# A change to a kernel

A Trainium2 kernel in Tile. Each change is traced through the code before it is run; then its result is given, and at the end why.

## The inputs

From the reference program:

~~~python
D_MODEL = 1024
BATCH = 1
SEQ = 1024
DEPTH = 1
CHUNK = 64
D_MIX = D_MODEL
D_HGRN = D_MIX // 2
D_CONV = D_MIX - D_HGRN
HGRN_HEAD_DIM = 128
HGRN_HEADS = D_HGRN // HGRN_HEAD_DIM
CONV_WIDTH = 3
CONV_GROUPS = 8
EPS = 1e-6
IN_COLS = 4 * D_HGRN + 4 * D_CONV
kernel_name = "hgrn2_shortconv_parallel_hybrid"
_drawn_inputs = setup_inputs
def setup_inputs(seed: int = 0) -> dict:
    key = jax.random.key(seed)
    ks = jax.random.split(key, 9)
    f32 = jnp.float32
    x = jax.random.normal(ks[0], (BATCH, SEQ, D_MODEL), f32)
    norm_gain = 1.0 + 0.02 * jax.random.normal(ks[1], (DEPTH, D_MODEL), f32)
    w_in = jax.random.normal(ks[2], (DEPTH, D_MODEL, IN_COLS), f32) * D_MODEL ** -0.5
    lb_logits = 1.0 + 0.1 * jax.random.normal(ks[3], (DEPTH + 1, D_HGRN), f32)
    conv_w = jax.random.normal(ks[4], (DEPTH, CONV_WIDTH, D_CONV), f32) * CONV_WIDTH ** -0.5
    hgrn_norm_gain = 1.0 + 0.02 * jax.random.normal(ks[5], (DEPTH, D_HGRN), f32)
    conv_norm_gain = 1.0 + 0.02 * jax.random.normal(ks[6], (DEPTH, D_CONV), f32)
    w_out = jax.random.normal(ks[7], (DEPTH, D_MIX, D_MODEL), f32) * D_MIX ** -0.5
    final_norm_gain = 1.0 + 0.02 * jax.random.normal(ks[8], (D_MODEL,), f32)
    return {"x": x, "norm_gain": norm_gain, "w_in": w_in, "lb_logits": lb_logits,
            "conv_w": conv_w, "hgrn_norm_gain": hgrn_norm_gain,
            "conv_norm_gain": conv_norm_gain, "w_out": w_out,
            "final_norm_gain": final_norm_gain}
def setup_inputs(seed=0):
    import zlib
    import numpy as np
    out = dict(_drawn_inputs(seed))
    spreads = {}
    factors = {}
    for name, (base, spread) in spreads.items():
        noise = np.random.default_rng([zlib.crc32(name.encode()), seed]).standard_normal(out[name].shape)
        drawn = base * np.exp(spread * noise) if base else spread * noise
        out[name] = __import__('jax').numpy.asarray(drawn.astype(out[name].dtype))
    for name, factor in factors.items():
        out[name] = (out[name] * factor).astype(out[name].dtype)
    return out
~~~

## The kernel

This version passes the check below. Parts that the changes do not touch are left out, as marked.

~~~python
import heapq
from contextlib import ExitStack
import concourse.bass as bass
import concourse.tile as tile
from concourse import mybir
from concourse.masks import make_identity
from concourse._compat import with_exitstack
F32 = mybir.dt.float32
F32R = mybir.dt.float32r
I32 = mybir.dt.int32
AF = mybir.ActivationFunctionType
ALU = mybir.AluOpType
PSUM = bass.MemoryType.PSUM
P = 128
D = 1024
S = 1024
NK = D // P
NT = S // P
W = 512
NH = 4
CH = 64
# ... lines 22 to 59 stand in the diff
    dram = ctx.enter_context(tc.tile_pool(name="dram", bufs=2, space=bass.MemoryType.DRAM))
# ... lines 61 to 69 stand in the diff
        return psa.tile([P, W], F32, tag=f"ps{i}", name=name)
    def f32(ap):
        return ap.bitcast(F32)
    XH = const.tile([P, 7, 4, W], F32R, name="XH")
    XL = const.tile([P, 7, 4, W], F32R, name="XL")
    rst = const.tile([P, NT], F32, name="rst")
    vo = const.tile([P, NT, W], F32, name="vo")
    mb = const.tile([P, 4, S], F32, name="mb")
    col = const.tile([P, NCOL], F32, name="col")
    epsc = const.tile([P, 1], F32, name="epsc")
    ones = const.tile([P, 1], F32, name="ones")
    zeros = const.tile([P, 1], F32, name="zeros")
    ident = const.tile([P, P], F32, name="ident")
    pa = [bank_a(t, f"pv{t}") for t in range(4)]
    V.memset(zeros, 0.0)
    V.memset(epsc, EPS)
    V.memset(ones, 1.0)
    for _ in range(NWARM):
        T.matmul(pa[3][:, :P], zeros.to_broadcast([P, P]), zeros.to_broadcast([P, P]), start=True, stop=True)
    make_identity(nc, ident)
    x0 = {}
    def x_at(hf, k):
        return x0[k] if hf == 0 else mb[:, k % 4, (k // 4) * W:(k // 4 + 1) * W]
    def v_parts(hf, k):
# ... lines 94 to 102 stand in the diff
        else:
            hi = hip.tile([P, W], F32R, tag="hi", name=f"wvh{k}")
            lo = lop.tile([P, W], F32R, tag="lo", name=f"wvl{k}")
        raw = rawp.tile([P, W], F32, tag="raw", name=f"wv{k}")
        nc.sync.dma_start(raw, wv[k])
        split(hi, lo, raw)
        wvs[k] = hi, lo
    V_ORDER = [range(NK), [4, 5, 6, 7, 0, 1, 2, 3]]
    def load_x(hf, k):
        if hf == 0:
            x0[k] = t512(f"x0_{k}")
        at = x_at(hf, k)
        hi, lo = v_parts(hf, k)
        g = col[:, C_NG + k:C_NG + k + 1]
        nc.sync.dma_start(at, xT[k, :, hf * W:(hf + 1) * W])
        if hf == 0 and k == 0:
            nc.sync.dma_start(col, cols)
        A.activation(hi, at, AF.Copy, scale=g)
        V.scalar_tensor_tensor(lo, at, g, f32(hi), op0=ALU.mult, op1=ALU.subtract)
    ssx = const.tile([P, 2, 4], F32, name="ssx")
    ssy = const.tile([P, 4], F32, name="ssy")
    def row_sum(t):
        xr = vo[:, 2 * t:2 * t + 2, :]
        nc.sync.dma_start(xr, x[t * P:(t + 1) * P, :].rearrange("p (a c) -> p a c", c=W))
# ... lines 127 to 154 stand in the diff
        (h0, k0), (h1, k1), (h2, k2), op = SUMS[which]
        eng.tensor_tensor(x_at(h0, k + k0), x_at(h1, k + k1), x_at(h2, k + k2), op=op)
    def split_sum(which, k):
        h0, k0 = SUMS[which][0]
        split(XH[:, which, k, :], XL[:, which, k, :], x_at(h0, k + k0))
    def v_mms(hf, tiles, k):
        xh, xl = v_parts(hf, k)
        wh, wl = wvs[k]
        for t, p_ in enumerate(tiles):
            c = slice(t * P, (t + 1) * P)
# ... lines 165 to 191 stand in the diff
                    channel_multiplier=-1)
    bones = const.tile([P, 2], F32, name="bones")
    G.memset(bones, 0.0)
    G.memset(bones[0:64, 0:1], 1.0 / 64)
    G.memset(bones[64:128, 1:2], 1.0 / 64)
    NS = 3
# ... lines 198 to 203 stand in the diff
    V.tensor_tensor(lbt[:, 1], l0, lbt[:, 0], op=ALU.subtract)
    V.tensor_tensor(lbt[:, 2], l1, lbt[:, 0], op=ALU.subtract)
    ex = const.tile([P, 2, NH], F32, name="ex")
    A.activation(ex, lbt[:, 1:3], AF.Exp)
    V.tensor_tensor(lbt[:, 3], ex[:, 0], ex[:, 1], op=ALU.add)
    V.reciprocal(lbt[:, 3], lbt[:, 3])
    lb = const.tile([P, NH], F32, name="lb")
# ... lines 211 to 330 stand in the diff
            n_ = f"{h}_{pr}"
            kp, qp = gates[hf][0][:, a * P:(a + 1) * P], qhs[hf][:, a * P:(a + 1) * P]
            psc = psb.tile([P, 2, P], F32, tag="ps", name=f"psc{n_}")
# ... lines 334 to 342 stand in the diff
            qp = qhs[hf][:, a * P:(a + 1) * P]
            vp = vo[:, pr, h * P:(h + 1) * P]
            sc, state = scbuf[(h * NT + pr) % NS], states.get(pr)
            po = psb.tile([P, 2, P], F32, tag="ps", name=f"po{n_}")
            if pr < NT - 1:
                T.matmul(po[:, 1], kts[pr], vp, start=True, stop=True)
# ... lines 349 to 410 stand in the diff
            pss = psb.tile([P, 2, 4], F32, tag="ps", name=f"pss{nm}")
# ... lines 412 to 554 stand in the diff
    jobs = [(0, g) for g in groups] + [(1, [t]) for t in range(NT)]
    xres, r0, r1 = {}, {}, {}
    ssl = const.tile([P, 1], F32, name="ssl")
    def out_mms(ps, slots, n, ks, c0=0, c1=W):
        for k in ks:
            hi, lo = wo[n, k]
            wh, wl = hi[:, c0:c1], lo[:, c0:c1]
            for p_, t in zip(ps, slots):
                p_ = p_[:, c0:c1]
                c = slice(t % 4 * P, (t % 4 + 1) * P)
                xh, xl = mixed(XH, k, t // 4)[:, c], mixed(XL, k, t // 4)[:, c]
                pe.mm(p_, xh, wh, start=(k == OUT_ORDER[0]), stop=False)
                pe.mm(p_, xh, wl, start=False, stop=False)
                pe.mm(p_, xl, wh, start=False, stop=(k == OUT_ORDER[-1]))
    def residual(i):
        if i < len(jobs):
            n, g = jobs[i]
            for t in g:
                xres[n, t] = t512(f"xo{n}_{t}")
                nc.sync.dma_start(xres[n, t], x[t * P:(t + 1) * P, n * W:(n + 1) * W])
    residual(0)
    residual(1)
# ... lines 577 to 582 stand in the diff
            ps = []
# ... lines 584 to 598 stand in the diff
                    if n == 0:
                        r0[t] = vo[:, t, :]
                    else:
                        r1[t] = t512(f"r1_{t}")
                r = (r0 if n == 0 else r1)[t][:, c0:c1]
                V.tensor_tensor(r, po[:, c0:c1], xr[:, c0:c1], op=ALU.add)
                A.activation(xr[:, c0:c1], r, AF.Square, accum_out=ssr[:, n, t:t + 1] if c0 == 0 else ssl)
                if n == 0:
                    G.tensor_tensor(r, r, gf[0], op=ALU.mult)
                elif last:
                    V.tensor_tensor(r, r, gf[1][:, c0:c1], op=ALU.mult)
# ... lines 610 to 614 left out
        y0, y1 = t512(f"y0_{t}", "keep"), t512(f"y1_{t}", "keep")
        V.tensor_tensor(rc, ssr[:, 0, t:t + 1], ssr[:, 1, t:t + 1], op=ALU.add)
        if last:
            V.tensor_scalar(rc, rc, 1.0 / D, EPS, op0=ALU.mult, op1=ALU.add)
            A.activation(rc, ssl, AF.Sqrt, bias=rc, scale=1.0 / D)
            V.reciprocal(rc, rc)
            V.tensor_scalar(y0, r0[t], rc, None, op0=ALU.mult)
            nc.sync.dma_start(ot[:, :W], y0)
            A.activation(y1[:, :W // 2], r1[t][:, :W // 2], AF.Copy, scale=rc)
            V.tensor_scalar(y1[:, W // 2:], r1[t][:, W // 2:], rc, None, op0=ALU.mult)
            nc.sync.dma_start(ot[:, W:], y1)
        else:
            A.activation(rc, rc, AF.Sqrt, bias=epsc, scale=1.0 / D)
            V.reciprocal(rc, rc)
            V.scalar_tensor_tensor(y1, r1[t], rc, gf[1], op0=ALU.mult, op1=ALU.mult)
            A.activation(y0, r0[t], AF.Copy, scale=rc)
# ... lines 631 to 634 left out
def _pack(inputs):
# ... lines 636 to 649 left out
    lb = np.asarray(inputs["lb_logits"]).reshape(2, NH, P).transpose(2, 0, 1).reshape(P, 2 * NH)
    cw = np.asarray(inputs["conv_w"])[0].reshape(3, 4, P).transpose(2, 1, 0).reshape(P, 12)
# ... lines 652 to 676 left out
~~~

## The check

Each version is built for the chip and then run in the instruction-level simulator with its race detector on. The run must end, and the outputs must be finite and agree with the reference within bounds. A version can fail by a data race, a semaphore race, a deadlock, NaN or inf, wrong values, a read of memory that it has not written, or a refusal by the build. The simulator fills memory that was never written with NaN and refuses most reads of bytes that still belong to an earlier tile. Tile gives a tile its slot at its first write; tiles of one tag take their slots in the order in which the code first writes them, while other ready work may be reordered; a deadlock over slots is found when the kernel is built.

## Change 1, to the kernel above

~~~diff
--- before.py
+++ after.py
@@ -22,38 +22,50 @@
 EPS = 1e-6
 NWARM = 8
 STEP = 18
-NLAG = 30
-AHEAD = 200
-TLAG = 6
+LEAD = 5
+NHL = 6
 C_NG, C_HLB, C_CW, C_CG, C_HG = 0, 8, 16, 28, 32
 NCOL = 36
 A11, A12, A22, S1, S2, S3, S4 = range(7)
 OPERAND = {"M1": (A11, "B11"), "M2": (A12, "B21"), "M3": (S4, "B22"), "M4": (A22, "T4"), "M5": (S1, "T1"),
            "M6": (S2, "T2"), "M7": (S3, "T3")}
 ORDER = ["M1", "M5", "M2", "M6", "M3", "M4", "M7"]
-ORDER0 = ["M1", "M2", "M5", "M4", "M6", "M3", "M7"]
+PLAIN = ["P5", "P6", "P7", "P8", "P1", "P2", "P3", "P4"]
+OPERAND.update({"P1": (A11, "B11"), "P2": (A12, "B21"), "P3": (A11, "B12"), "P4": (A12, "B22"), "P5": (S3, "B11"),
+                "P6": (S4, "B21"), "P7": (S3, "B12"), "P8": (S4, "B22")})
 class Stream:
     def __init__(self, nc):
-        self.T, self.n, self.heap, self.seq = nc.tensor, 0, [], 0
+        self.T, self.n, self.heap, self.work, self.seq = nc.tensor, 0, [], [], 0
     def mm(self, *args, **kw):
         self.T.matmul(*args, **kw)
         self.n += 1
+        self.due()
         if self.heap and self.heap[0][0] <= self.n:
             heapq.heappop(self.heap)[2]()
+            self.due()
+    def due(self):
+        while self.work and self.work[0][0] <= self.n:
+            heapq.heappop(self.work)[2]()
     def later(self, delay, fn):
         heapq.heappush(self.heap, (self.n + delay, self.seq, fn))
         self.seq += 1
+    def at(self, delay, *fns):
+        for fn in fns:
+            heapq.heappush(self.work, (self.n + delay, self.seq, fn))
+            self.seq += 1
     def flush(self):
-        while self.heap:
-            heapq.heappop(self.heap)[2]()
+        while self.heap or self.work:
+            q = min((q for q in (self.work, self.heap) if q), key=lambda q: q[0][0])
+            self.n = max(self.n, q[0][0])
+            heapq.heappop(q)[2]()
 @with_exitstack
 def hybrid_block(ctx: ExitStack, tc: tile.TileContext, xT, x, wv, wpair, wout, cols, fgain, out):
     nc = tc.nc
     A, V, G, T = nc.scalar, nc.vector, nc.gpsimd, nc.tensor
     const = ctx.enter_context(tc.tile_pool(name="const", bufs=1))
-    hip = ctx.enter_context(tc.tile_pool(name="hip", bufs=6))
-    lop = ctx.enter_context(tc.tile_pool(name="lop", bufs=6))
-    rawp = ctx.enter_context(tc.tile_pool(name="rawp", bufs=4))
+    hip = ctx.enter_context(tc.tile_pool(name="hip", bufs=NHL))
+    lop = ctx.enter_context(tc.tile_pool(name="lop", bufs=NHL))
+    rawp = ctx.enter_context(tc.tile_pool(name="rawp", bufs=6))
     tmp = ctx.enter_context(tc.tile_pool(name="tmp", bufs=8))
     qk = ctx.enter_context(tc.tile_pool(name="qk", bufs=2))
     sm = ctx.enter_context(tc.tile_pool(name="sm", bufs=2))
@@ -61,9 +73,9 @@
     psa = ctx.enter_context(tc.tile_pool(name="psa", bufs=1, space=PSUM))
     psb = ctx.enter_context(tc.tile_pool(name="psb", bufs=2, space=PSUM))
     pst = ctx.enter_context(tc.tile_pool(name="pst", bufs=2, space=PSUM))
-    ctx.enter_context(tc.manual_schedule(engines={mybir.EngineType.PE, mybir.EngineType.SP}))
+    ctx.enter_context(tc.manual_schedule(engines={mybir.EngineType.PE, mybir.EngineType.SP, mybir.EngineType.Activation, mybir.EngineType.DVE, mybir.EngineType.Pool}))
     pe = Stream(nc)
-    BUFS = {"tmp": 8, "keep": 4, "cn": 3}
+    BUFS = {"tmp": 8, "keep": 3, "cn": 3}
     def t512(name, tag="tmp"):
         return tmp.tile([P, W], F32, tag=tag, name=name, bufs=BUFS[tag])
     def bank_a(i, name):
@@ -94,9 +106,9 @@
         b = ((S2, S1), (S3, S4))[hf][k // 4]
         return XH[:, b, k % 4, :], XL[:, b, k % 4, :]
     wvs = {}
-    def split(hi, lo, src, eng=V):
+    def split(hi, lo, src):
         A.copy(hi, src)
-        eng.tensor_tensor(lo, src, f32(hi), op=ALU.subtract)
+        V.tensor_tensor(lo, src, f32(hi), op=ALU.subtract)
     def load_wv(k):
         if k < 4:
             hi, lo = XH[:, A22, k, :], XL[:, A22, k, :]
@@ -127,28 +139,25 @@
         A.activation(xr, xr, AF.Square, accum_out=ssx[:, 0, t:t + 1])
     def half_row_sum(i):
         t, a = divmod(i, 2)
-        xr = t512(f"xr{i}", "keep" if i < 4 else "cn") if i < 7 else qk.tile([P, W], F32, tag="kh", name="xr7")
+        xr = t512(f"xr{i}", "keep" if i < 3 else "cn") if i < 6 else qk.tile([P, W], F32, tag="kh", name=f"xr{i}")
         nc.sync.dma_start(xr, x[(4 + t) * P:(5 + t) * P, a * W:(a + 1) * W])
         A.activation(xr, xr, AF.Square, accum_out=(ssy if a else ssx[:, 1])[:, t:t + 1])
     def stats(hf):
         r = rst[:, 4 * hf:4 * hf + 4]
-        with tc.high_priority(AHEAD):
-            if hf == 1:
-                V.tensor_tensor(ssx[:, 1], ssx[:, 1], ssy, op=ALU.add)
-            A.activation(r, ssx[:, hf], AF.Sqrt, bias=epsc, scale=1.0 / D)
-            V.reciprocal(r, r)
-    def normalise(hf):
-        pr = pst.tile([P, W], F32, tag="t", name=f"pr{hf}")
+        if hf == 1:
+            V.tensor_tensor(ssx[:, 1], ssx[:, 1], ssy, op=ALU.add)
+        A.activation(r, ssx[:, hf], AF.Sqrt, bias=epsc, scale=1.0 / D)
+        V.reciprocal(r, r)
+    prs = {}
+    def spread(hf):
+        prs[hf] = pst.tile([P, W], F32, tag="t", name=f"pr{hf}")
         for t in range(4):
-            T.transpose(pr[:, t * P:(t + 1) * P], rst[:, 4 * hf + t:4 * hf + t + 1].to_broadcast([P, P]), ident)
-        for k in (0, 4, 1, 5, 2, 6, 3, 7):
-            at = x_at(hf, k)
-            with tc.high_priority(AHEAD):
-                V.scalar_tensor_tensor(at, at, col[:, C_NG + k:C_NG + k + 1], pr, op0=ALU.mult, op1=ALU.mult)
-    def split_a(b, eng, ks=range(4)):
-        for k in ks:
-            at = x_at(*{A11: (0, k), A12: (0, k + 4), A22: (1, k + 4)}[b])
-            split(XH[:, b, k, :], XL[:, b, k, :], at, eng)
+            T.transpose(prs[hf][:, t * P:(t + 1) * P], rst[:, 4 * hf + t:4 * hf + t + 1].to_broadcast([P, P]), ident)
+    def normalise(hf, k):
+        at = x_at(hf, k)
+        V.scalar_tensor_tensor(at, at, col[:, C_NG + k:C_NG + k + 1], prs[hf], op0=ALU.mult, op1=ALU.mult)
+    def split_a(b, k, fn=split):
+        fn(XH[:, b, k, :], XL[:, b, k, :], x_at(*{A11: (0, k), A12: (0, k + 4), A22: (1, k + 4)}[b]))
     SUMS = {S3: ((0, 0), (0, 0), (1, 0), ALU.subtract), S1: ((1, 0), (1, 0), (1, 4), ALU.add),
             S2: ((1, 4), (1, 4), (0, 0), ALU.subtract), S4: ((0, 4), (0, 4), (1, 4), ALU.subtract)}
     def x_sum(which, k, eng):
@@ -165,27 +174,8 @@
             pe.mm(p_, xh[:, c], wh, start=(k == V_ORDER[hf][0]), stop=False)
             pe.mm(p_, xh[:, c], wl, start=False, stop=False)
             pe.mm(p_, xl[:, c], wh, start=False, stop=(k == V_ORDER[hf][-1]))
-    def v_out(hf, tiles):
-        for t, p_ in enumerate(tiles):
-            with tc.high_priority(AHEAD):
-                A.activation(vo[:, 4 * hf + t, :], p_, AF.Copy, scale=rst[:, 4 * hf + t:4 * hf + t + 1])
-    pe.later(7 * 12 + 6, lambda: normalise(0))
-    for k in range(NK):
-        load_wv(k)
-        load_x(0, k)
-        if 2 <= k < 6:
-            row_sum(k - 2)
-        if k == NK - 1:
-            stats(0)
-        v_mms(0, pa, k)
-    for i, k in enumerate(V_ORDER[1]):
-        load_x(1, k)
-        if 1 <= i < 5:
-            half_row_sum(2 * i - 2)
-            half_row_sum(2 * i - 1)
-    stats(1)
-    pe.later(24, lambda: normalise(1))
-    pb = [psb.tile([P, W], F32, tag="ps", name=f"pv{t}") for t in range(4, 6)]
+    def v_out(hf, t, p_):
+        A.activation(vo[:, 4 * hf + t, :], p_, AF.Copy, scale=rst[:, 4 * hf + t:4 * hf + t + 1])
     mask = const.tile([P, P], F32, name="mask")
     G.memset(mask, 1.0)
     G.affine_select(out=mask, in_=mask, pattern=[[1, P]], compare_op=ALU.is_ge, fill=0.0, base=0,
@@ -198,6 +188,20 @@
     scbuf = [const.tile([P, P], F32, name=f"sc{i}") for i in range(NS)]
     for s_ in scbuf:
         G.memset(s_, 0.0)
+    pe.later(7 * 12 + 6, lambda: spread(0))
+    for k in range(NK):
+        load_wv(k)
+        load_x(0, k)
+        if 2 <= k < 6:
+            row_sum(k - 2)
+        if k == 6:
+            stats(0)
+        if k == NK - 1:
+            load_x(1, V_ORDER[1][0])
+            load_x(1, V_ORDER[1][1])
+            half_row_sum(0)
+            half_row_sum(1)
+        v_mms(0, pa, k)
     lbt = const.tile([P, 4, NH], F32, name="lbt")
     l0, l1 = col[:, C_HLB:C_HLB + NH], col[:, C_HLB + NH:C_HLB + 2 * NH]
     V.tensor_tensor(lbt[:, 0], l0, l1, op=ALU.max)
@@ -211,120 +215,141 @@
     V.tensor_tensor(lb, ex[:, 0], lbt[:, 3], op=ALU.mult)
     oml = const.tile([P, NH], F32, name="oml")
     V.tensor_scalar(oml, lb, -1.0, 1.0, op0=ALU.mult, op1=ALU.add)
-    noml = const.tile([P, NH], F32, name="noml")
-    V.tensor_scalar(noml, oml, -1.0, None, op0=ALU.mult)
     npair = wpair.shape[0]
-    wops = {}
-    def prep(n):
-        b = {}
-        for name, i in (("b11", 0), ("b12", 1), ("b21", 3), ("b22", 2)):
-            b[name] = rawp.tile([P, W], F32, tag="raw", name=f"{name}_{n}")
-            nc.sync.dma_start(b[name], wpair[n, i])
-        ops = {}
-        def part(name, src):
-            hi = hip.tile([P, W], F32R, tag="hi", name=f"h{name}_{n}")
-            lo = lop.tile([P, W], F32R, tag="lo", name=f"l{name}_{n}")
-            split(hi, lo, src)
-            ops[name] = hi, lo
-        def diff(name, a, b_):
-            t = pst.tile([P, W], F32, tag="t", name=f"{name}_{n}")
-            V.tensor_tensor(t, a, b_, op=ALU.subtract)
-            return t
-        t = {}
-        def operand(name):
-            if name not in t:
-                t[name] = {
-                    "T1": lambda: diff("t1", b["b12"], b["b11"]),
-                    "T2": lambda: diff("t2", b["b22"], operand("T1")),
-                    "T3": lambda: diff("t3", b["b22"], b["b12"]),
-                    "T4": lambda: diff("t4", b["b21"], operand("T2")),
-                }.get(name, lambda: b[name.lower()])()
-            return t[name]
-        for step in ORDER0 if n == 0 else ORDER:
-            part(OPERAND[step][1], operand(OPERAND[step][1]))
-        wops[n] = ops
-    def product(ps, a, w, first):
+    products = [(0, m) for m in PLAIN] + [(n, m) for n in range(1, npair) for m in ORDER]
+    raws, sums, ops = {}, {}, {}
+    def fetch(n, *names):
+        for name in names:
+            raws.setdefault(n, {})[name] = rawp.tile([P, W], F32, tag="raw", name=f"{name}_{n}")
+            nc.sync.dma_start(raws[n][name], wpair[n, ("B11", "B12", "B22", "B21").index(name)])
+    def t_sum(n, name):
+        b = raws[n]
+        x, y = {"T1": ("B12", "B11"), "T2": ("B22", "T1"), "T3": ("B22", "B12"), "T4": ("B21", "T2")}[name]
+        sums[n, name] = pst.tile([P, W], F32, tag="t", name=f"{name}_{n}")
+        V.tensor_tensor(sums[n, name], b[x], b[y] if y in b else sums[n, y], op=ALU.subtract)
+    def split_w(g):
+        n, step = products[g]
+        name = OPERAND[step][1]
+        src = raws[n][name] if name in raws[n] else sums[n, name]
+        hi = hip.tile([P, W], F32R, tag="hi", name=f"h{name}_{n}")
+        lo = lop.tile([P, W], F32R, tag="lo", name=f"l{name}_{n}")
+        A.copy(hi, src)
+        pe.at(4, lambda: V.tensor_tensor(lo, src, f32(hi), op=ALU.subtract))
+        ops[n, name] = hi, lo
+    def prepare(g):
+        if g >= len(products):
+            return
+        n, step = products[g]
+        if n == 0:
+            return
+        name = OPERAND[step][1]
+        if name[0] == "T" and (n, name) not in sums:
+            if name == "T4" and (n, "T2") not in sums:
+                t_sum(n, "T2")
+            t_sum(n, name)
+        pe.at(3, lambda: split_w(g))
+        if n + 1 < npair and step in ("M6", "M7"):
+            some = {"M6": ("B11", "B12", "B21"), "M7": ("B22",)}[step]
+            pe.at(4, lambda: fetch(n + 1, *[b for b in some if b not in raws.get(n + 1, {})]))
+    def product(ps, a, w, first, last=True):
         wh_, wl_ = w
-        more = {} if first else {"skip_group_check": True}
+        more = {} if first or not last else {"skip_group_check": True}
         for k in range(4):
             c = slice(k * P, (k + 1) * P)
             pe.mm(ps, wh_[:, c], XH[:, a, k, :], start=(first and k == 0), stop=False, **more)
             pe.mm(ps, wh_[:, c], XL[:, a, k, :], start=False, stop=False, **more)
-            pe.mm(ps, wl_[:, c], XH[:, a, k, :], start=False, stop=(k == 3), **more)
-    free = [2, 0, 3, 1]
-    def pair(n, c11, c12, c22, c21, mid=None):
-        ops = wops.pop(n)
-        ib, id_, ia, ie = free
-        free[:] = [ia, id_, ie, ib]
-        def keep(name, ps):
-            t = t512(f"{name}_{n}", "keep")
-            with tc.high_priority(AHEAD):
-                A.copy(t, ps)
-            return t
-        banks = {key: bank_a(i, f"p{key}_{n}") for key, i in (("b", ib), ("d", id_), ("a", ia), ("e", ie))}
-        kept = {}
-        for i, step in enumerate(ORDER0 if n == 0 else ORDER):
-            key, first, name = {"M1": ("b", True, "m1"), "M2": ("a", True, None), "M3": ("d", False, None),
-                                "M4": ("e", True, "m4"), "M5": ("d", True, "m5"), "M6": ("b", False, "u2"),
-                                "M7": ("b", False, None)}[step]
-            ps = banks[key]
-            product(ps, OPERAND[step][0], ops[OPERAND[step][1]], first)
-            if name is not None:
-                kept[name] = keep(name, ps)
-            if step == "M2":
-                c11(ps, kept["m1"])
-            elif step == "M3":
-                c12(ps, kept["u2"])
-            elif step == "M7":
-                c22(ps, kept["m5"])
-                c21(ps, kept["m4"])
-            if i == 2 and n + 1 < npair:
-                prep(n + 1)
-            if step == "M6" and mid is not None:
-                mid()
+            pe.mm(ps, wl_[:, c], XH[:, a, k, :], start=False, stop=(last and k == 3), **more)
+    def bank_b(name):
+        return psb.tile([P, W], F32, tag="ps", name=name)
+    where = {}
+    order = [2, 3, 0, 1]
+    for n in range(1, npair):
+        where[n] = dict(zip("bdae", order))
+        order = [order[2], order[1], order[3], order[0]]
+    banks, kept = {}, {}
+    def keep(name, n, ps):
+        kept[n, name] = t512(f"{name}_{n}", "keep")
+        A.copy(kept[n, name], ps)
+    def run(g, handlers):
+        n, step = products[g]
+        c11, c12, c22, c21 = handlers
+        if n == 0:
+            i = int(step[1])
+            if i % 2:
+                banks[0, "p"] = bank_a({1: 0, 3: 1, 5: 2, 7: 3}[i], f"p{i}_0")
+            ps = banks[0, "p"]
+            prepare(g + LEAD)
+            product(ps, OPERAND[step][0], ops[0, OPERAND[step][1]], i % 2 == 1, i % 2 == 0)
+            if i % 2 == 0:
+                {2: c11, 4: c12, 6: c21, 8: c22}[i](ps, None if i < 5 else rs1)
+            return
+        key = {"M1": "b", "M2": "a", "M3": "d", "M4": "e", "M5": "d", "M6": "b", "M7": "b"}[step]
+        first = step in ("M1", "M2", "M4", "M5")
+        if first:
+            i = where[n][key]
+            banks[n, key] = bank_a(i, f"p{key}_{n}")
+        ps = banks[n, key]
+        prepare(g + LEAD)
+        product(ps, OPERAND[step][0], ops.pop((n, OPERAND[step][1])), first)
+        if step in ("M1", "M4", "M5", "M6"):
+            keep({"M1": "m1", "M4": "m4", "M5": "m5", "M6": "u2"}[step], n, ps)
+        elif step == "M2":
+            c11(ps, kept.pop((n, "m1")))
+        elif step == "M3":
+            c12(ps, kept.pop((n, "u2")))
+        else:
+            c22(ps, kept.pop((n, "m5")))
+            c21(ps, kept.pop((n, "m4")))
     def add(out_, ps, t):
-        V.tensor_tensor(out_, ps, t, op=ALU.add)
-    def head(h, n):
+        if t is None:
+            A.copy(out_, ps)
+        else:
+            V.tensor_tensor(out_, ps, t, op=ALU.mult if t is rs1 else ALU.add)
+    def head(h):
         gates = [None, None]
         gts = sm.tile([P, NT, 2], F32, tag="gt", name=f"gt{h}")
-        qhs = [qk.tile([P, W], F32, tag="qh", name=f"qh{h}_{hf}") for hf in range(2)]
-        lbc, omc, nomc = lb[:, h:h + 1], oml[:, h:h + 1], noml[:, h:h + 1]
+        qhs = [None, None]
+        lbc, omc = lb[:, h:h + 1], oml[:, h:h + 1]
         def forget(hf):
+            lag = (110, 154)[hf] if h == 0 else 0
             def on(ps, t):
                 nm = f"{h}_{hf}"
-                s_ = t512(f"f{nm}")
+                s_ = t512(f"f{nm}", "cn" if h == 0 else "tmp")
                 add(s_, ps, t)
-                A.activation(s_, s_, AF.Sigmoid)
                 kh = qk.tile([P, W], F32, tag="kh", name=f"kh{nm}")
-                A.activation(kh, s_, AF.Identity, scale=nomc, bias=omc)
-                A.activation(s_, s_, AF.Identity, scale=omc, bias=lbc)
-                e = t512(f"e{nm}")
-                for c0 in range(0, W, CH):
-                    V.tensor_tensor_scan(e[:, c0:c0 + CH], s_[:, c0:c0 + CH], zeros.to_broadcast([P, CH]), 1.0, op0=ALU.mult,
-                                         op1=ALU.add)
-                ei = t512(f"ei{nm}")
-                for c0 in range(0, W, W // 4):
-                    V.reciprocal(ei[:, c0:c0 + W // 4], e[:, c0:c0 + W // 4])
+                pe.at(lag + 4, lambda: A.activation(s_, s_, AF.Sigmoid),
+                      lambda: A.activation(s_, s_, AF.Identity, scale=omc, bias=lbc))
+                pe.at(lag + 16, lambda: A.activation(kh, s_, AF.Identity, scale=-1.0, bias=ones))
+                pe.at(lag + 20, lambda: decays(s_, kh, nm))
+            def decays(s_, kh, nm):
+                e, ei = t512(f"e{nm}"), t512(f"ei{nm}")
                 ev = e.rearrange("p (a b c) -> p a b c", b=2, c=CH)
                 eiv = ei.rearrange("p (a b c) -> p a b c", b=2, c=CH)
+                khv = kh.rearrange("p (a b c) -> p a b c", b=2, c=CH)
                 gt = gts[:, 4 * hf:4 * hf + 4]
-                A.copy(gt, ev[:, :, :, CH - 1])
-                G.tensor_tensor(kh, kh, ei, op=ALU.mult)
-                khv = kh.rearrange("p (a b c) -> p a b c", b=2, c=CH)
-                G.tensor_tensor(khv[:, :, 0, :], khv[:, :, 0, :], gt[:, :, 0:1].to_broadcast([P, 4, CH]), op=ALU.mult)
-                G.tensor_tensor(ev[:, :, 0, :], ev[:, :, 0, :], eiv[:, :, 0, CH - 1:CH].to_broadcast([P, 4, CH]),
-                                op=ALU.mult)
                 gates[hf] = kh, e
+                def scan(c0):
+                    V.tensor_tensor_scan(e[:, c0:c0 + CH], s_[:, c0:c0 + CH], zeros.to_broadcast([P, CH]), 1.0,
+                                         op0=ALU.mult, op1=ALU.add)
+                for i in range(8):
+                    pe.at(i, lambda i=i: scan(i * CH))
+                pe.at(10, lambda: A.copy(gt, ev[:, :, :, CH - 1]))
+                for i in range(4):
+                    pe.at(9 + 5 * i, lambda c0=i * P: V.reciprocal(ei[:, c0:c0 + P], e[:, c0:c0 + P]))
+                pe.at(27, lambda: G.tensor_tensor(kh, kh, ei, op=ALU.mult),
+                      lambda: G.tensor_tensor(ev[:, :, 0, :], ev[:, :, 0, :],
+                                              eiv[:, :, 0, CH - 1:CH].to_broadcast([P, 4, CH]), op=ALU.mult),
+                      lambda: G.tensor_tensor(khv[:, :, 0, :], khv[:, :, 0, :],
+                                              gt[:, :, 0:1].to_broadcast([P, 4, CH]), op=ALU.mult))
             return on
         def query(hf):
+            lag = (130, 174)[hf] if h == 0 else (38, 62)[hf]
             def on(ps, t):
+                qhs[hf] = qk.tile([P, W], F32, tag="qh", name=f"qh{h}_{hf}")
                 add(qhs[hf], ps, t)
+                pe.at(lag, lambda: V.tensor_tensor(qhs[hf], qhs[hf], gates[hf][1], op=ALU.mult))
             return on
-        pair(n, forget(0), query(0), query(1), forget(1))
-        for hf in range(2):
-            V.tensor_tensor(qhs[hf], qhs[hf], gates[hf][1], op=ALU.mult)
         gg = sm.tile([P, NT - 1], F32, tag="gg", name=f"gg{h}")
-        V.tensor_tensor(gg, gts[:, 0:NT - 1, 1], gts[:, 1:NT, 0], op=ALU.mult)
         kts, states, decayed = {}, {}, {}
         def scores(pr):
             hf, a = divmod(pr, 4)
@@ -334,9 +359,8 @@
             T.matmul(psc[:, 0], kp, qp, start=True, stop=True)
             T.transpose(psc[:, 1], kp, ident)
             kts[pr] = sm.tile([P, P], F32, tag="kt", name=f"kt{n_}", bufs=3)
-            with tc.high_priority(AHEAD):
-                A.copy(kts[pr], psc[:, 1])
-                V.copy_predicated(scbuf[(h * NT + pr) % NS], mask.bitcast(I32), psc[:, 0])
+            pe.at(2, lambda: A.copy(kts[pr], psc[:, 1]),
+                  lambda: V.copy_predicated(scbuf[(h * NT + pr) % NS], mask.bitcast(I32), psc[:, 0]))
         def combine(pr):
             hf, a = divmod(pr, 4)
             n_ = f"{h}_{pr}"
@@ -349,62 +373,79 @@
             if state is not None:
                 T.matmul(po[:, 0], qp, state, start=True, stop=False)
             T.matmul(po[:, 0], sc, vp, start=(state is None), stop=True)
-            if pr < NT - 1:
-                st = sm.tile([P, P], F32, tag="state", name=f"st{n_}")
-                g = gg[:, pr:pr + 1]
-                with tc.high_priority(AHEAD):
+            def after():
+                if pr == 0:
+                    V.tensor_tensor(gg[:, 0:3], gts[:, 0:3, 1], gts[:, 1:4, 0], op=ALU.mult)
+                if pr == 2:
+                    V.tensor_tensor(gg[:, 3:], gts[:, 3:NT - 1, 1], gts[:, 4:NT, 0], op=ALU.mult)
+                if pr < NT - 1:
+                    st = sm.tile([P, P], F32, tag="state", name=f"st{n_}")
+                    g = gg[:, pr:pr + 1]
                     if state is None:
                         V.tensor_scalar(st, po[:, 1], g, None, op0=ALU.mult)
                     else:
                         V.scalar_tensor_tensor(st, po[:, 1], g, decayed[pr], op0=ALU.mult, op1=ALU.add)
-                states[pr + 1] = st
+                    states[pr + 1] = st
+                A.copy(vp, po[:, 0])
+                A.activation(po[:, 0], po[:, 0], AF.Square, accum_out=ssa[:, h, pr:pr + 1])
+            def decay():
+                decayed[pr + 1] = sm.tile([P, P], F32, tag="dec", name=f"dec{n_}")
+                A.activation(decayed[pr + 1], states[pr + 1], AF.Copy, scale=gg[:, pr + 1:pr + 2])
+            pe.at(2, after)
+            if pr < NT - 1:
                 if pr < NT - 2:
-                    decayed[pr + 1] = sm.tile([P, P], F32, tag="dec", name=f"dec{n_}")
-                    A.activation(decayed[pr + 1], st, AF.Copy, scale=gg[:, pr + 1:pr + 2])
-            A.copy(vp, po[:, 0])
-            sq = sm.tile([P, P], F32, tag="sq", name=f"sq{n_}", bufs=1)
-            A.activation(sq, po[:, 0], AF.Square, accum_out=ssa[:, h, pr:pr + 1])
-            if pr < NT - 1:
-                pe.later(STEP if pr else STEP + 8, lambda: combine(pr + 1))
-                if pr < NT - 2:
+                    pe.at(6, decay)
                     pe.later(1, lambda: scores(pr + 2))
+                pe.later(STEP, lambda: combine(pr + 1))
             else:
-                head_norm(h)
-        pe.later(20, lambda: scores(0))
-        pe.later(30, lambda: scores(1))
-        pe.later(50, lambda: combine(0))
+                pe.at(8, lambda: head_norm(h))
+        def start():
+            pe.later(0, lambda: scores(0))
+            pe.later(8, lambda: scores(1))
+            pe.later(STEP + 4, lambda: combine(0))
+        return (forget(0), query(0), query(1), forget(1)), start
     ssa = const.tile([P, NH, NT], F32, name="ssa")
     def head_norm(h):
         s = ssa[:, h, :]
         A.activation(s, s, AF.Sqrt, bias=epsc, scale=1.0 / P)
-        V.reciprocal(s, s)
-        for hf in range(2):
+        pe.at(3, lambda: V.reciprocal(s, s))
+        def scale(hf):
             ov = vo[:, 4 * hf:4 * hf + 4, h * P:(h + 1) * P]
             G.tensor_tensor(ov, ov, s[:, 4 * hf:4 * hf + 4].unsqueeze(2).to_broadcast([P, 4, P]), op=ALU.mult)
+        pe.at(8, lambda: scale(0))
+        pe.at(16, lambda: scale(1))
     def conv_y(j, hf):
         return mb[:, j, hf * W:(hf + 1) * W]
-    def conv_in(j, n):
+    def conv_in(j):
         cw = [col[:, C_CW + 3 * j + i:C_CW + 3 * j + i + 1] for i in range(3)]
-        us = [t512(f"us{j}_{hf}") for hf in range(2)]
+        us = [None, None]
+        cs = [None, None]
+        def tap(hf, i):
+            y, cu = conv_y(j, hf), us[hf]
+            V.scalar_tensor_tensor(y[:, i:], cu[:, :W - i], cw[2 - i], y[:, i:], op0=ALU.mult, op1=ALU.add)
+            if hf == 1:
+                V.scalar_tensor_tensor(y[:, :i], us[0][:, W - i:], cw[2 - i], y[:, :i], op0=ALU.mult, op1=ALU.add)
         def conv(hf):
-            y, cu = conv_y(j, hf), us[hf]
-            A.activation(y, cu, AF.Copy, scale=cw[2])
-            for i in (1, 2):
-                V.scalar_tensor_tensor(y[:, i:], cu[:, :W - i], cw[2 - i], y[:, i:], op0=ALU.mult, op1=ALU.add)
+            pe.at(3, lambda: V.tensor_tensor(us[hf], us[hf], cs[hf], op=ALU.mult))
+            pe.at(7, lambda: A.activation(conv_y(j, hf), us[hf], AF.Copy, scale=cw[2]))
+            pe.at(14, lambda: tap(hf, 1))
+            pe.at(20, lambda: tap(hf, 2))
+        def on_u(hf):
+            def on(ps, t):
+                us[hf] = t512(f"us{j}_{hf}")
+                add(us[hf], ps, t)
                 if hf == 1:
-                    V.scalar_tensor_tensor(y[:, :i], us[0][:, W - i:], cw[2 - i], y[:, :i], op0=ALU.mult, op1=ALU.add)
-        c1 = t512(f"c{j}_1")
-        def on_c0(ps, t):
-            c0 = t512(f"c{j}_0")
-            add(c0, ps, t)
-            V.tensor_tensor(us[0], us[0], c0, op=ALU.mult)
-            conv(0)
-        def on_u1(ps, t):
-            add(us[1], ps, t)
-            V.tensor_tensor(us[1], us[1], c1, op=ALU.mult)
-        pair(n, lambda ps, t: add(us[0], ps, t), on_c0, lambda ps, t: add(c1, ps, t), on_u1)
-        conv(1)
-    def conv_out(j, n):
+                    conv(1)
+            return on
+        def on_c(hf):
+            def on(ps, t):
+                cs[hf] = t512(f"c{j}_{hf}")
+                add(cs[hf], ps, t)
+                if hf == 0:
+                    conv(0)
+            return on
+        return on_u(0), on_c(0), on_c(1), on_u(1)
+    def conv_out(j):
         cg = col[:, C_CG + j:C_CG + j + 1]
         def norm(hf, sq):
             nm = f"{j}_{hf}"
@@ -412,143 +453,158 @@
             for t in range(4):
                 T.matmul(pss[:, :, t], sq[:, t * P:(t + 1) * P], bones, start=True, stop=True)
             r2 = sm.tile([P, 2, 4], F32, tag="r2", name=f"r2{nm}")
-            A.activation(r2, pss, AF.Sqrt, bias=epsc, scale=1.0)
-            V.reciprocal(r2, r2)
+            pe.at(3, lambda: A.activation(r2, pss, AF.Sqrt, bias=epsc, scale=1.0))
+            pe.at(12, lambda: V.reciprocal(r2, r2))
             def to_rows():
                 prr = psb.tile([2 * 4, P], F32, tag="ps", name=f"prr{nm}")
                 T.transpose(prr, r2.rearrange("p g t -> p (g t)"), ident)
                 rr = sm.tile([2 * 4, P], F32, tag="rr", name=f"rr{nm}", bufs=1)
-                A.copy(rr, prr)
-                pe.later(8, lambda: store(rr))
+                pe.at(2, lambda: A.copy(rr, prr))
+                pe.at(9, lambda: store(rr))
             def store(rr):
                 rows = dram.tile([2 * 4, P], F32, tag="rows", name=f"rows{nm}")
                 nc.sync.dma_start(rows, rr)
-                pe.later(16, lambda: load(rows))
+                pe.at(22, lambda: load(rows))
             def load(rows):
                 rs2 = t512(f"rs2{nm}", "cn")
                 for g in range(2):
                     nc.sync.dma_start(rs2[g * 64:(g + 1) * 64, :],
                                       rows[g * 4:(g + 1) * 4].rearrange("t p -> (t p)").partition_broadcast(64))
-                pe.later(16, lambda: scale(rs2))
+                pe.at(28, lambda: scale(rs2))
             def scale(rs2):
                 y = conv_y(j, hf)
                 V.scalar_tensor_tensor(y, y, cg, rs2, op0=ALU.mult, op1=ALU.mult)
-            pe.later(14, to_rows)
+            pe.later(24, to_rows)
         def on_b(hf):
             def on(ps, t):
-                nm = f"{j}_{hf}"
                 y = conv_y(j, hf)
-                b = t512(f"b{nm}", "cn")
+                b = t512(f"b{j}_{hf}", "cn")
                 add(b, ps, t)
-                V.tensor_tensor(y, y, b, op=ALU.mult)
-                A.activation(b, y, AF.Square)
-                pe.later(NLAG, lambda: norm(hf, b))
+                pe.at(4, lambda: V.tensor_tensor(y, y, b, op=ALU.mult))
+                pe.at(9, lambda: A.activation(b, y, AF.Square))
+                pe.later(26, lambda: norm(hf, b))
             return on
         def on_z(hf):
             def on(ps, t):
-                nm = f"{j}_{hf}"
                 y = conv_y(j, hf)
-                z = t512(f"z{nm}")
+                z, sg = t512(f"z{j}_{hf}"), t512(f"sg{j}_{hf}")
                 add(z, ps, t)
-                sg = t512(f"sg{nm}")
-                A.activation(sg, z, AF.Sigmoid)
-                G.tensor_tensor(z, z, sg, op=ALU.mult)
-                zs[hf] = z
-                if hf == 0:
-                    G.tensor_tensor(y, y, z, op=ALU.mult)
+                pe.at(4, lambda: A.activation(sg, z, AF.Sigmoid))
+                pe.at(10, lambda: G.tensor_tensor(z, z, sg, op=ALU.mult))
+                pe.at(16, lambda: G.tensor_tensor(y, y, z, op=ALU.mult))
             return on
-        zs = [None, None]
-        def on_b1(ps, t):
-            on_b(1)(ps, t)
-            y = conv_y(j, 1)
-            G.tensor_tensor(y, y, zs[1], op=ALU.mult)
-        pair(n, on_b(0), on_z(0), on_z(1), on_b1)
+        return on_b(0), on_z(0), on_z(1), on_b(1)
     place = {4: (A11, 0), 5: (A11, 2), 6: (A12, 0), 7: (A12, 2), 0: (S2, 0), 1: (S2, 2), 2: (S1, 0), 3: (S1, 2)}
     def mixed(part, k, hf):
         b, u = place[k]
         return part[:, b, u + hf, :]
-    def conv_split():
-        for k in range(4, 8):
-            for hf in range(2):
-                hi = mixed(XH, k, hf)
-                A.copy(hi, conv_y(k - 4, hf))
-                V.tensor_tensor(mixed(XL, k, hf), conv_y(k - 4, hf), f32(hi), op=ALU.subtract)
-    def gate_a(i, n, mid=None):
-        todo = []
+    def put(k, hf, src):
+        hi = mixed(XH, k, hf)
+        A.copy(hi, src)
+        pe.at(4, lambda: V.tensor_tensor(mixed(XL, k, hf), src, f32(hi), op=ALU.subtract))
+    gated = {}
+    def gate_a(i):
         def on(j, hf):
             def on_(ps, t):
                 z = t512(f"za{j}_{hf}")
                 sg = qk.tile([P, W], F32, tag="kh", name=f"sga{j}_{hf}")
                 add(z, ps, t)
-                A.activation(sg, z, AF.Sigmoid)
-                G.tensor_tensor(z, z, sg, op=ALU.mult)
+                pe.at(4, lambda: A.activation(sg, z, AF.Sigmoid))
+                pe.at(10, lambda: G.tensor_tensor(z, z, sg, op=ALU.mult))
+                gated[j, hf] = z
                 def channels():
-                    pt = psb.tile([P, W], F32, tag="ps", name=f"pt{j}_{hf}")
+                    pt = bank_b(f"pt{j}_{hf}")
                     for t_ in range(4):
                         T.transpose(pt[:, t_ * P:(t_ + 1) * P], vo[:, 4 * hf + t_, j * P:(j + 1) * P], ident)
-                    V.scalar_tensor_tensor(z, pt, col[:, C_HG + j:C_HG + j + 1], z, op0=ALU.mult, op1=ALU.mult)
-                    todo.append((j, hf, z))
-                pe.later(1, channels)
+                    pe.at(3, lambda: V.scalar_tensor_tensor(z, pt, col[:, C_HG + j:C_HG + j + 1], z, op0=ALU.mult,
+                                                            op1=ALU.mult))
+                pe.later(18, channels)
             return on_
-        pair(n, on(2 * i, 0), on(2 * i + 1, 0), on(2 * i + 1, 1), on(2 * i, 1), mid)
-        return todo
-    def a_split(todo):
-        for j, hf, z in todo:
-            hi = mixed(XH, j, hf)
-            A.copy(hi, z)
-            V.tensor_tensor(mixed(XL, j, hf), z, f32(hi), op=ALU.subtract)
-    v_out(0, pa)
-    tiles = pb + [bank_a(0, "pv6"), bank_a(1, "pv7")]
-    for i, k in enumerate(V_ORDER[1]):
+        return on(2 * i, 0), on(2 * i + 1, 0), on(2 * i + 1, 1), on(2 * i, 1)
+    tiles = [bank_b("pv4"), bank_b("pv5"), bank_a(0, "pv6"), bank_a(1, "pv7")]
+    rs1 = t512("rs1", "keep")
+    pe.later(62, lambda: spread(1))
+    pe.at(66, lambda: A.copy(rs1, prs[1]))
+    first = ("B11", "B21", "B12", "B22")
+    L = lambda k: lambda: load_x(1, k)
+    N = lambda hf, *ks: [lambda k=k: normalise(hf, k) for k in ks]
+    B = lambda b, *ks: [lambda k=k: split_a(b, k) for k in ks]
+    X = lambda s, *ks: [lambda k=k: x_sum(s, k, V) for k in ks]
+    XS = lambda s, *ks: [lambda k=k: split_sum(s, k) for k in ks]
+    O = lambda hf, *ts: [lambda t=t: v_out(hf, t, (pa, tiles)[hf][t]) for t in ts]
+    H = lambda *js: [lambda i=i: half_row_sum(i) for i in js]
+    SW = lambda g: [lambda: split_w(g)]
+    work = {
+        0: O(0, 0, 1) + N(0, 0) + [L(6)] + O(0, 2) + N(0, 1) + O(0, 3) + H(2, 3) + N(0, 2),
+        1: [L(7)] + N(0, 3, 4) + H(4, 5) + N(0, 5) + B(A11, 0),
+        2: [L(0), lambda: fetch(0, *first)] + H(6, 7) + N(0, 6, 7) + B(A11, 1),
+        3: [L(1)] + B(A11, 2, 3) + [lambda: stats(1)] + B(A12, 0),
+        4: [L(2)] + SW(0) + B(A12, 1, 2),
+        5: [L(3)] + SW(1) + B(A12, 3),
+        6: N(1, 0, 4) + SW(2) + N(1, 1, 5),
+        7: N(1, 2, 6) + SW(3) + N(1, 3, 7),
+        8: X(S3, 0) + O(1, 0, 1) + X(S1, 0) + B(A22, 0) + O(1, 2, 3) + X(S3, 1) + [lambda: fetch(1, *first)],
+        9: X(S1, 1) + B(A22, 1) + XS(S1, 0) + X(S3, 2),
+        10: X(S1, 2) + B(A22, 2) + XS(S1, 1),
+        11: X(S3, 3) + X(S1, 3) + B(A22, 3),
+        12: XS(S1, 2, 3) + X(S2, 0),
+        13: X(S2, 1, 2, 3) + XS(S2, 0),
+        14: XS(S2, 1, 2),
+        15: XS(S2, 3) + X(S4, 0, 1),
+        16: X(S4, 2, 3),
+        17: XS(S4, 0, 1),
+        18: XS(S4, 2, 3),
+        19: XS(S3, 0, 1),
+        20: XS(S3, 2, 3),
+    }
+    for i, todo in work.items():
+        for j, fn in enumerate(todo):
+            pe.at(12 * i + j * 10 // len(todo), fn)
+    for k in V_ORDER[1]:
         v_mms(1, tiles, k)
-        if i == 0:
-            split_a(A11, V)
-        if i == 2:
-            prep(0)
-            split_a(A12, G)
-        if i == 3:
-            for k_ in range(4):
-                x_sum(S3, k_, V)
-                x_sum(S1, k_, V)
-                split_sum(S1, k_)
-        if i >= 4:
-            split_a(A22, G, [k])
-    v_out(1, tiles)
-    for k in range(4):
-        x_sum(S2, k, V)
-        split_sum(S2, k)
-        x_sum(S4, k, V)
-        split_sum(S4, k)
-    for k in range(4):
-        split_sum(S3, k)
     wo = {}
     OUT_ORDER = [4, 5, 6, 7, 0, 1, 2, 3]
     def load_out(n, k):
         i = OUT_ORDER.index(k)
         if n == 1:
             hi, lo = [part[:, (S3, A22)[i // 4], i % 4, :] for part in (XH, XL)]
-        elif i >= 5:
-            hi, lo = [part[:, S4, i - 5, :] for part in (XH, XL)]
+        elif i >= NHL:
+            hi, lo = [part[:, S4, i - NHL, :] for part in (XH, XL)]
         else:
             hi = hip.tile([P, W], F32R, tag="hi", name=f"woh{k}")
             lo = lop.tile([P, W], F32R, tag="lo", name=f"wol{k}")
         raw = rawp.tile([P, W], F32, tag="raw", name=f"wo{n}_{k}")
         nc.sync.dma_start(raw, wout[n, k])
-        split(hi, lo, raw)
         wo[n, k] = hi, lo
+        def go():
+            A.copy(hi, raw)
+            pe.at(3, lambda: V.tensor_tensor(lo, raw, f32(hi), op=ALU.subtract))
+        return go
+    tasks = []
     for h in range(NH):
-        head(h, 3 * h)
-        conv_in(h, 3 * h + 1)
-        conv_out(h, 3 * h + 2)
-    first = gate_a(0, 12)
-    def mid():
-        conv_split()
-        a_split(first)
-        for k in OUT_ORDER[:5]:
-            load_out(0, k)
-    second = gate_a(1, 13, mid)
-    for k in OUT_ORDER[5:]:
-        load_out(0, k)
+        tasks += [head(h), (conv_in(h), None), (conv_out(h), None)]
+    tasks += [(gate_a(0), None), (gate_a(1), None)]
+    for g, (n, step) in enumerate(products):
+        if n == npair - 1:
+            i = ORDER.index(step)
+            if i == 1:
+                for k in (4, 5):
+                    put(k, 0, conv_y(k - 4, 0))
+            if i == 3:
+                for k in (6, 7):
+                    put(k, 0, conv_y(k - 4, 0))
+            if i == 4:
+                for k in (0, 1):
+                    pe.at(4 + 4 * k, lambda k=k: put(k, 0, gated[k, 0]))
+            if i == 6:
+                pe.at(6, lambda: put(2, 0, gated[2, 0]))
+            if i >= 2:
+                pe.at(2, load_out(0, OUT_ORDER[i - 2]))
+        run(g, tasks[n][0])
+        if step == "M7" and n % 3 == 0 and 0 < n < 3 * NH:
+            pe.at(32, tasks[n][1])
+        if n == 0 and step == "P4":
+            pe.at(150, tasks[0][1])
     ssr = const.tile([P, 2, NT], F32, name="ssr")
     rf = const.tile([P, NT], F32, name="rf")
     groups = [[0, 1]] + [[t] for t in range(2, NT)]
@@ -577,6 +633,16 @@
     gf = [qk.tile([P, W], F32, tag="qh", name=f"gf{n}") for n in range(2)]
     for n in range(2):
         nc.sync.dma_start(gf[n], fgain[n * W:(n + 1) * W].partition_broadcast(P))
+    for i in range(5, NK):
+        pe.at(2 + 6 * (i - 5), load_out(0, OUT_ORDER[i]))
+    pe.at(5, lambda: put(3, 0, gated[3, 0]))
+    for i, k in enumerate((4, 5, 6, 7)):
+        pe.at(20 + 6 * i, lambda k=k: put(k, 1, conv_y(k - 4, 1)))
+    for i, k in enumerate((0, 1, 3, 2)):
+        pe.at(44 + 6 * i, lambda k=k: put(k, 1, gated[k, 1]))
+    for i in range(NK):
+        pe.at(80 + 12 * i, lambda k=OUT_ORDER[i]: load_out(1, k)())
+    free = list(order)
     for i, (n, g) in enumerate(jobs):
         last = i == len(jobs) - 1
         for c0, c1 in [(0, W // 2), (W // 2, W)] if last else [(0, W)]:
@@ -584,15 +650,7 @@
             for t in g:
                 ps.append(bank_a(free[0], f"po{n}_{t}_{c0}"))
                 free.append(free.pop(0))
-            if i == 0:
-                out_mms(ps, g, n, OUT_ORDER[:6])
-                pe.flush()
-                a_split(second)
-                for k in range(NK):
-                    load_out(1, OUT_ORDER[k])
-                out_mms(ps, g, n, OUT_ORDER[6:])
-            else:
-                out_mms(ps, g, n, OUT_ORDER, c0, c1)
+            out_mms(ps, g, n, OUT_ORDER, c0, c1)
             for t, po in zip(g, ps):
                 xr = xres[n, t]
                 if c0 == 0:
~~~

### Trace

1. The hunks in order:
- Constants: `LEAD`, `NHL`, PLAIN products P1..P8. `Stream` gains a second queue `work`. `hip`/`lop` stay at 6, `rawp` goes to 6, `keep` drops to 3, and all five engines become manually ordered.
- `half_row_sum`, `stats`, `spread`, `normalise`, `split_a`: the xr tiles move among `keep`, `cn` and `kh`; `pr` sits in `pst`.
- Phase 1: x loads, `lbt`, no `noml`.
- Weights: `fetch`, `t_sum`, `split_w`, `prepare`; raw, hi, lo and PSUM `t` slots.
- `run`: banks ps0..3, `kept`.
- `head`: `forget`, `decays`, `query`, `scores`, `combine`, deferred by `pe.at` and `pe.later`.
- `conv_in`, `conv_out`, `gate_a`: deferred likewise.
- The `work` table for phase 2, the task loop, `load_out`, and the output phase.

2. The clock. `mm` does `self.n += 1` and then `due()`, which runs every work item with `self.work[0][0] <= self.n`. A callback therefore runs at its exact count, and a nested `at` counts from there. `T.matmul` in `scores` and `combine` does not count. Let B be n when the phase 2 table is pushed. `v_mms(1, ...)` issues 8*4*3 = 96, and each product issues 12. P5 ends at B+108, P6 at B+120, P7 at B+132, P8 at B+144, P1 at B+156, P2 at B+168, P3 at B+180, P4 at B+192. Pair n=1 fills B+192..B+276.

3. Are x parts ready? k=4 and k=5 load in phase 1. `L(6)` is at B+3 (needed after B+24), `L(7)` at B+12 (after B+36), `L(0)` at B+24 (after B+48), `L(3)` at B+60 (after B+84). All are emitted before the reads.

4. Does P5 read S3 before `split_sum`? P5 reads `XH[:, S3]` from B+97, while `XS(S3,...)` starts at B+228. Here S3 and S4 still hold the unnormalised second half, since `v_parts(1, k)` names them, and `add` multiplies by `rs1`. `rs1` is copied at B+66 after `spread(1)` at B+62, and `stats(1)` comes at about B+42. M3 reads S4 from B+241, with its splits at B+204..B+226. M7 reads S3 from B+265, with its splits done by B+250. This closes.

5. Sums in place. `X(S3,k)` precedes `X(S1,k)` for each k, and `B(A22,k)` precedes `X(S2,k)`. S2 = A22 - S3 = A21 + A22 - A11, which is right. S4 takes A12 - S2 after that. Closed.

6. Banks. pv6 first writes ps0 at mm B+7, and `O(0,0)` is emitted at the first mm. P5 takes ps2 at B+97, read by `O(0,2)` at B+4. P1 takes ps0 after `O(1,2)` in work 8. n=1 uses ps2, 3, 0, 1, each already read by a handler.

7. Slots. `hip`: four ops of n=0, then M1 and T1 of n=1 fill six. The seventh (`split_w` at B+159) follows B11's last reader P1, at B+156. In steady state g..g+5 are live, which is six. `raw`: at M6's preparation B11 is spent, so 3 + 3 = 6. `keep`: at most three live, with `rs1` read last at P8 (B+144). `tmp`: us0_0 first writes at B+228, when x0_4..7 have had their last reads. Head 0 keeps f in `cn`. No cycle appears.

8. T sums: T2 reads T1 and T4 reads T2, with two `pst` slots; each takes one PSUM input. The Trainium skill's PSUM page says a VectorE instruction may take at most one tensor input from PSUM, and this holds.

9. Head gates, head 0. Handlers are `(forget(0), query(0), query(1), forget(1))`, unpacked as c11, c12, c22, c21. So P6 calls `forget(1)`, P8 `query(1)`, P2 `forget(0)`, P4 `query(0)`.
`forget(1)` runs at B+120 with lag 154. `decays` is at lag+20, so B+294. Scans run at B+294..B+301, reciprocals at B+303..B+318. `pe.at(27, ... G.tensor_tensor(ev[:, :, 0, :], ...` falls at B+321.
`query(1)` runs at B+144 with lag 174, so `V.tensor_tensor(qhs[hf], qhs[hf], gates[hf][1], op=ALU.mult)` falls at B+318.
Is the multiply emitted before e is rescaled? 318 < 321, so yes.

10. The other half: `forget(0)` at B+168, lag 110, `decays` at B+298, G at B+325. `query(0)` is at B+192 + 130 = B+322, again three counts early. `gates[hf]` is set by then, so Python does not stop, and e is scanned, so nothing unwritten is read.

11. Could Tile reorder it right? Dependencies follow the order in which the code issues instructions, so the read of e comes first and G's write waits for it. This is an ordered WAR, not a race. In the earlier code the qh multiply was issued after `pair` returned, after the G rescale.

12. Later heads, counts from the pair's start: `forget(0)` at 36, G at 36+20+27 = 83, query at 60+38 = 98. For hf=1: G at 84+47 = 131, query at 84+62 = 146. These are right, so the order is wrong only for head 0.

13. The effect. For the first 64 positions of each pair, e should be divided by its value at position 63. Keys still receive the `gt` factor, so scores and state reads of those rows lack 1/e_last per channel. `lb` is near 0.5 and gates average about 0.75, so e_last is roughly 0.75^64, about 1e-8. Those rows' outputs become almost zero, and the later norm with `epsc` 1e-6 cannot restore them. Half the rows of head 0, one eighth of the mixed channels, are finite but wrong.

14. Remaining places. `start` is at B+192+150 = B+342, after the multiplies and G. `gg[:, 0:3]` needs only half 0, and `gg[:, 3:]` is formed at pr==2 before use at pr 3. `conv` multiplies us by c at +3, with both written. `pe.at` in the output phase splits `wo` with the reads following; `load_out(0, ...)` for early k is issued inside the last pair. Some output lines are left out.

15. Weighing: no deadlock or missing write shows in the printed lines. The certain fault on every schedule is the early qh multiply of head 0, three counts before the G rescale in both halves. The forecast is finite, wrong values.

Verdict before the run: it gives wrong values (chance of passing: 6 in 100).

### Result

The version deadlocked.

~~~text
DeadlockException: Deadlock detected!
Tile B22_5_1476 (needed by I-1477, InstDMACopy from kernel.py::224) is waiting for a slot of tag 'raw' of pool 'rawp' (bufs=6); all of that tag's slots are held by B11_5_1360, B12_4_1089, B12_5_1362, B21_4_1091, B21_5_1364, B22_4_1199.
Tile qh1_1_1420 (needed by I-1421, InstTensorTensor from kernel.py::307) is waiting for a slot of tag 'qh' of pool 'qk' (bufs=2); all of that tag's slots are held by qh0_1_647, qh1_0_1340.
Tile po0_6_1508 (needed by I-1509, InstMatmult from kernel.py::372) is waiting for a slot of tag 'ps' of pool 'psb' (bufs=2); all of that tag's slots are held by po0_5_1444, psc0_7_1449.
If the tiles on a line above must be live at the same time, raise bufs= for their tag or give some of them another tag.
  line 731, in kernel: with tile.TileContext(nc, schedule_with_timeline_sim=True) as tc:
~~~

## Why change 1 failed

Another version passed the same check. Against the failing version (the hunks that bear on the fault; 3 others are left out):

~~~diff
--- before.py
+++ after.py
@@ -311,7 +311,7 @@
         qhs = [None, None]
         lbc, omc = lb[:, h:h + 1], oml[:, h:h + 1]
         def forget(hf):
-            lag = (110, 154)[hf] if h == 0 else 0
+            lag = (44, 116)[hf] if h == 0 else 0
             def on(ps, t):
                 nm = f"{h}_{hf}"
                 s_ = t512(f"f{nm}", "cn" if h == 0 else "tmp")
@@ -343,7 +343,7 @@
                                               gt[:, :, 0:1].to_broadcast([P, 4, CH]), op=ALU.mult))
             return on
         def query(hf):
-            lag = (130, 174)[hf] if h == 0 else (38, 62)[hf]
+            lag = (82, 154)[hf] if h == 0 else (38, 62)[hf]
             def on(ps, t):
                 qhs[hf] = qk.tile([P, W], F32, tag="qh", name=f"qh{h}_{hf}")
                 add(qhs[hf], ps, t)
@@ -604,7 +602,7 @@
         if step == "M7" and n % 3 == 0 and 0 < n < 3 * NH:
             pe.at(32, tasks[n][1])
         if n == 0 and step == "P4":
-            pe.at(150, tasks[0][1])
+            pe.at(86, tasks[0][1])
     ssr = const.tile([P, 2, NT], F32, name="ssr")
     rf = const.tile([P, NT], F32, name="rf")
     groups = [[0, 1]] + [[t] for t in range(2, NT)]
~~~

Head 0's chain starts too late for the two `qh` slots.

Count mms from B, when the phase 2 table is pushed. P4 ends at B+192, so `pe.at(150, tasks[0][1])` starts the chain at B+342. `combine(0)` follows at `STEP + 4`, nominally B+364, and each later one 18 mms on: `combine(4)` at 436, `combine(5)` at 454, `combine(7)` at 490.

Head 1 is pair n=3, B+360 to B+444. At its M7, `query(1)` issues `add(qhs[hf], ps, t)`, the first write of `qh1_1`. The slots are held by `qh1_0` and by `qh0_1`, which `combine(7)` still has to read.

DVE is in `manual_schedule`, so I-1421 blocks everything issued behind it. That includes `after()` for `po0_5` and the `copy_predicated` for `psc0_7`. Both `ps` slots stay held, `po0_6` cannot be written, `combine(7)` never comes and `qh0_1` is never freed. The `raw` line is likely downstream: the T4 and T3 sums of n=4, the last readers of the held n=4 blocks, come after I-1421.

The deciding rules, slots given at first write and a manually ordered engine, come from the check and the code; the message names the held slots.

`pe.at(86, ...)` cures it: start B+278, `combine(7)` about B+426, before 444. The shorter lags make the gates ready in time. In the first kernel DVE was not manually ordered, and its chain ended well before the next head's first `qh` write: `combine(7)` nominally 184 mms after pair 0, that write at 228.

On a chip. The build stops while the instructions are being ordered, so no program exists and nothing reaches a chip.

The trace in hindsight. Step 7 is the false one. It lists `hip`, `raw`, `keep` and `tmp`, then concludes "No cycle appears" without counting `qh` (two bufs) or psb `ps`. Step 14 had "`start` is at B+192+150 = B+342" but stopped at the gates. Adding 22 + 7*18 gives 490, against `qh1_1` at B+444 from the trace's own pair lengths.

The second fault, in steps 9 to 13, stands in the printed code as far as its counts go: the query multiplies at 318 and 322 come before G's rescales at 321 and 325. It was not run, since the build stopped first, and the size of the error is an estimate. The passing version does not have it: rescales at 283 and 259, multiplies at 298 and 274. Step 15's "no deadlock" rested on step 7. In step 4 the last S4 split is at B+221, not B+226, which changes nothing.

To carry over. When delayed callbacks run on manually ordered engines, follow each chain to its last reader and compare that count with the first write that reuses the slot, for every tag with few bufs.
